# A change to a kernel

A Trainium2 kernel in Tile. Each change is traced through the code before it is run; then its result is given, and at the end why.

## The inputs

From the reference program:

~~~python
D_MODEL = 1024
BATCH = 1
SEQ = 1024
DEPTH = 1
GM_WIDTH = D_MODEL
GM_GROUPS = 8
GM_GROUP_DIM = GM_WIDTH // GM_GROUPS
GM_CHUNK = 128
SSM_D_INNER = 2 * D_MODEL
SSM_HEAD_DIM = 64
SSM_HEADS = SSM_D_INNER // SSM_HEAD_DIM
SSM_GROUPS = 8
SSM_HEADS_PER_GROUP = SSM_HEADS // SSM_GROUPS
SSM_STATE = 128
SSM_CONV = 4
SSM_CHUNK = 128
SSM_CONV_DIM = SSM_D_INNER + 2 * SSM_GROUPS * SSM_STATE
N_BRANCH = 2
SPLITS = (
    GM_WIDTH,
    2 * GM_WIDTH,
    3 * GM_WIDTH,
    3 * GM_WIDTH + SSM_D_INNER,
    3 * GM_WIDTH + SSM_D_INNER + SSM_CONV_DIM,
    3 * GM_WIDTH + SSM_D_INNER + SSM_CONV_DIM + SSM_HEADS,
    3 * GM_WIDTH + SSM_D_INNER + SSM_CONV_DIM + SSM_HEADS + D_MODEL,
)
N_IN = 3 * GM_WIDTH + SSM_D_INNER + SSM_CONV_DIM + SSM_HEADS + N_BRANCH * D_MODEL
EPS = 1e-6
kernel_name = "hybrid_gmlp_ssd_gated_merge"
_drawn_inputs = setup_inputs
def setup_inputs(seed: int = 0) -> dict:
    key = jax.random.key(seed)
    ks = jax.random.split(key, 24)
    nrm = jax.random.normal
    L, D = DEPTH, D_MODEL
    dt0 = jnp.exp(jax.random.uniform(ks[10], (L, SSM_HEADS), minval=np.log(1e-3), maxval=np.log(1e-1)))
    return {
        "x": nrm(ks[0], (BATCH, SEQ, D), jnp.float32),
        "c": nrm(ks[1], (BATCH, D), jnp.float32),
        "ada_w": nrm(ks[2], (L, D, 3 * D), jnp.float32) * D ** -0.5,
        "ada_b": 0.01 * nrm(ks[3], (L, 3 * D), jnp.float32),
        "norm_w": 1.0 + 0.1 * nrm(ks[4], (L, D), jnp.float32),
        "w_in": nrm(ks[5], (L, D, N_IN), jnp.float32) * D ** -0.5,
        "gm_ln_w": 1.0 + 0.1 * nrm(ks[6], (L, GM_WIDTH), jnp.float32),
        "gm_ln_b": 0.01 * nrm(ks[7], (L, GM_WIDTH), jnp.float32),
        "gm_ws": nrm(ks[8], (L, GM_GROUPS, GM_CHUNK, GM_CHUNK), jnp.float32) * GM_CHUNK ** -0.5,
        "gm_bs": 1.0 + 0.1 * nrm(ks[9], (L, GM_GROUPS, GM_CHUNK), jnp.float32),
        "conv_w": nrm(ks[11], (L, SSM_CONV, SSM_CONV_DIM), jnp.float32) * SSM_CONV ** -0.5,
        "conv_b": 0.01 * nrm(ks[12], (L, SSM_CONV_DIM), jnp.float32),
        "dt_bias": dt0 + jnp.log(-jnp.expm1(-dt0)),
        "a_log": jnp.log(jax.random.uniform(ks[13], (L, SSM_HEADS), minval=1.0, maxval=16.0)),
        "d_skip": 1.0 + 0.1 * nrm(ks[14], (L, SSM_HEADS), jnp.float32),
        "ssm_norm_w": 1.0 + 0.1 * nrm(ks[15], (L, SSM_D_INNER), jnp.float32),
        "w_proj_a": nrm(ks[16], (L, GM_WIDTH, D), jnp.float32) * GM_WIDTH ** -0.5,
        "w_proj_b": nrm(ks[17], (L, SSM_D_INNER, D), jnp.float32) * SSM_D_INNER ** -0.5,
        "w_out": nrm(ks[18], (L, D, D), jnp.float32) * D ** -0.5,
        "final_norm_w": 1.0 + 0.1 * nrm(ks[19], (D,), jnp.float32),
    }
def setup_inputs(seed=0):
    import zlib
    import numpy as np
    out = dict(_drawn_inputs(seed))
    spreads = {}
    factors = {'ada_b': 5.493,
     'gm_ln_w': 3.422,
     'gm_ln_b': 39.527,
     'conv_b': 24.003,
     'd_skip': 20.294,
     'gm_bs': 2.72}
    for name, (base, spread) in spreads.items():
        noise = np.random.default_rng([zlib.crc32(name.encode()), seed]).standard_normal(out[name].shape)
        drawn = base * np.exp(spread * noise) if base else spread * noise
        out[name] = __import__('jax').numpy.asarray(drawn.astype(out[name].dtype))
    for name, factor in factors.items():
        out[name] = (out[name] * factor).astype(out[name].dtype)
    return out
~~~

## The kernel

This version passes the check below. Parts that the changes do not touch are left out, as marked.

~~~python
from contextlib import ExitStack
import concourse.bass as bass
import concourse.tile as tile
from concourse import mybir
from concourse._compat import with_exitstack
from concourse.masks import make_identity
F32 = mybir.dt.float32
F32R = mybir.dt.float32r
I32 = mybir.dt.int32
AF = mybir.ActivationFunctionType
ALU = mybir.AluOpType
PSUM = bass.MemoryType.PSUM
# ... lines 13 to 18 left out
NG = 8
HPG = 4
# ... lines 21 to 35 left out
):
# ... lines 37 to 83 left out
    def rsqrt(dst, v, tmp):
        V.tensor_scalar(dst.bitcast(I32), v.bitcast(I32), -0.5, float(0x5F3759DF),
                        op0=ALU.mult, op1=ALU.add)
        for _ in range(3):
# ... lines 88 to 108 left out
    hpool = tc.tile_pool(name="hpool", bufs=1, reuse_waits="tile")
# ... lines 110 to 112 left out
    for nm in BN:
        bop[nm] = [[hp.tile([P, 512], F32R, name=f"{nm}{v}{k}", tag=f"{nm}{v}{k}") for k in range(4)] for v in "hl"]
    KS = (0, 4, 1, 5, 2, 6, 3, 7)
# ... lines 116 to 119 left out
    def ax(name, tag="pm"):
        return psum0.tile([P, 512], F32, name=name, tag=tag, bufs=2 if tag == "px" else 1)
# ... lines 122 to 134 left out
    with tc.tile_pool(name="p0", bufs=1, reuse_waits="tile") as p0:
        pxs = {(0, 0): ax("px0_0", "px")}
# ... lines 137 to 156 left out
        at = 0
# ... lines 158 to 190 left out
        def warm(n):
            for _ in range(n):
# ... lines 193 to 221 left out
        def transposes(n, h):
            k = KS[n]
            px = pxs[n, h] if n + h == 0 else ax(f"px{n}_{h}", "px")
            for i in range(4):
                tp(px[:, i * P : (i + 1) * P], xt[4 * h + i][:, k * P : (k + 1) * P], ident)
            pxs[n, h] = px
        def rows_of_h(n, h):
            k, md, px = KS[n], mds[n], pxs[n, h]
# ... lines 230 to 238 left out
            if n + h:
                for t in (hh, hf):
                    pin(A.activation(t, px, AF.Identity, scale=md[:, 1:2], bias=md[:, 0:1]))
            else:
                pin(V.tensor_scalar(hf, px, md[:, 1:2], md[:, 0:1], op0=ALU.mult, op1=ALU.add))
# ... lines 244 to 313 left out
        for _ in range(6):
# ... lines 315 to 323 left out
        for _ in range(2):
# ... lines 325 to 330 left out
        for _ in start:
# ... lines 332 to 337 left out
                transposes(n, b)
                if n % 2 == 0:
                    dt_products(k)
                modulation(n)
                if n % 2:
                    t_sum(k, 2)
                    t_sum(k, 3)
                rows_of_h(n, a)
                if n % 2 == 0:
                    t_sum(k, 0)
                rows_of_h(n, b)
                if n % 2:
                    t_part(k, "t3")
                    t_part(k, "t2")
                else:
                    t_sum(k, 1)
            if n == 2:
                return {
                    4: lambda: (transposes(1, 1), rows_of_h(1, 1), matvec(n)),
                    8: lambda: (transposes(n, a), second()),
                }
            return {2: lambda: (matvec(n), transposes(n, a)), 7: second}
        def between(n, at):
            if n == KT - 1 and at == 6:
                dt_products(3)
            elif at == 2 and n > 1:
                k = (n - 2) // 2
                if n % 2:
                    t_part(k, "t4")
                else:
                    t_part(k, "t1")
        for n in range(1, KT):
            todo = prepare(n + 1) if n + 1 < KT else {}
            for at, _ in enumerate(first_products(n), 1):
                if at == 1 and n + 2 < KT:
                    load_aw(n + 2)
                    load_w0(n + 2)
                if at in todo:
                    todo[at]()
                if at == 2 and n < KT - 1:
                    split_w0(n + 1)
                between(n, at)
    wpool = tc.tile_pool(name="wpool", bufs=1, reuse_waits="tile")
    wp = wpool.__enter__()
    wspool = tc.tile_pool(name="wspool", bufs=1, reuse_waits="tile")
    wsp = wspool.__enter__()
    gmpool = tc.tile_pool(name="gmpool", bufs=1, side="right", reuse_waits="tile")
    gm = gmpool.__enter__()
    gxpool = tc.tile_pool(name="gxpool", bufs=1, side="right", reuse_waits="tile")
    gx = gxpool.__enter__()
    def first_gate(i):
        sg = wide(f"sg{i}")
        for h in range(2):
            A.activation(sg[:, h * 512 : (h + 1) * 512], accs[i][h], AF.Tanh, scale=0.5)
        later(2 + i, store, th_d[i * P : (i + 1) * P, :], sg)
    def small_parameters():
        load(dtb, dt_bias.to_broadcast([P, NH]))
        load(abc, a_log.to_broadcast([P, NH]))
        load(dsk, d_skip.to_broadcast([P, NH]))
        pkb = wide("pkb").rearrange("p (i q) -> p i q", q=P)
        G.memset(pkb[:, 0], 0.0)
        at = 0
        for src, n in [(conv_b, 32), (ssm_norm_w, 16), (gm_ln_w, 8), (gm_ln_b, 8)]:
            load(pkb[at : at + n, 0], src[0].rearrange("(r q) -> r q", q=P))
            at += n
        load(pkb[:, 1], conv_w[0].rearrange("k (i q) -> (k i) q", q=P))
        later(4, small_parameters2, pkb)
    def small_parameters2(pkb):
        pp = bank("pp1")
        for i in range(2):
            tp(pp[:, i * P : (i + 1) * P], pkb[:, i], ident)
        for i in range(2):
            V.tensor_copy((par2, cwt)[i], pp[:, i * P : (i + 1) * P])
        for hh in range(2):
            part = slice(hh * HD, (hh + 1) * HD)
            V.tensor_copy(dskt[part, :], dsk.rearrange("p (i h) -> p i h", h=2)[part, :, hh])
    def first_dt():
        dtt = wide("dtt")[:, 0:512]
        pin(V.tensor_copy(dtt, pd))
        later(2, store, dt_d, dtt)
    def bank(name):
        if pairs_done:
            pairs_done.append(name)
            if len(pairs_done) % 4 == 2:
                return psum.tile([P, 512], F32, name=name, tag="px", bufs=2)
        return psum.tile([P, 512], F32, name=name, tag="bk", bufs=6)
    tasks = []
    slot = [0]
    def later(delay, f, *a):
        tasks.append((slot[0] + delay, f, a))
    def run_tasks():
        slot[0] += 1
        due = [t for t in tasks if t[0] <= slot[0]]
        for t in due:
            tasks.remove(t)
            t[1](*t[2])
    def wt(name, tag, bufs, dt=F32R):
        return (wsp if tag == "ws" else wp).tile([P, 512], dt, name=name, tag=tag, bufs=bufs)
    def pair_weights(name, c1, c2):
        a = {}
        for nm, col, k0 in (("11", c1, 0), ("21", c2, 0), ("22", c2, 4), ("12", c1, 4)):
            a[nm] = t = wt(f"a{nm}{name}", "ws", 8, F32)
            load(t.rearrange("p (k c) -> p k c", k=4),
                 w_in[k0 * P : (k0 + 4) * P, col : col + P].rearrange("(k p) c -> p k c", p=P))
        s1, s2, s4 = (wt(f"s{i}{name}", "ws", 8, F32) for i in (1, 2, 4))
        s3 = a["21"]
        parts = {"p1": a["11"], "p5": s1, "p6": s2, "p3": s4, "p2": a["12"], "p7": s3, "p4": a["22"]}
        ops = {}
        def parts_of(*nms):
            for nm in nms:
                if nm not in ops:
                    ops[nm] = wt(f"{nm}{name}h", "wh", 8), wt(f"{nm}{name}l", "wl", 8)
                (hi, lo), t = ops[nm], parts[nm]
                A.copy(hi, t)
                V.tensor_sub(lo, t, f32(hi))
        V.tensor_add(s1, s3, a["22"])
        V.tensor_sub(s2, s1, a["11"])
        V.tensor_sub(s4, a["12"], s2)
        V.tensor_sub(s3, a["11"], s3)
        parts_of("p1", "p5", "p6", "p3", "p2", "p7", "p4")
        return ops
    def product(ps, l, bn, first=True):
        (lh, ll), (rh, rl) = l, bop[bn]
        for n, (lw, r) in enumerate(((lh, rh), (lh, rl), (ll, rh))):
            for k in range(4):
                pin(PE.matmul(ps, lw[:, k * P : (k + 1) * P], r[k], start=first and n + k == 0,
                              stop=n == 2 and k == 3, skip_group_check=not first))
        run_tasks()
    pending, pairs_done = [], []
    def pair(name, ops, done1, done2, after=None, whole=False):
        keep = pin if name in first_c1 and not p2r else lambda i: i
        after = after or (lambda n: None)
        def out(f, *a):
            with tc.high_priority():
                keep(f(*a))
        def p2():
            pz = bank(f"z{name}")
            product(pz, ops["p2"], "b21")
            out(V.tensor_add, c1[:, 0:512], c1[:, 0:512], pz)
        px = psum.tile([P, 512], F32, name=f"x{name}", tag="px", bufs=2)
        product(px, ops["p1"], "b11")
        c1 = first_c1.pop(name) if name in first_c1 else wide(f"c1{name}")
        out(A.copy, c1[:, 0:512], px)
        after(0)
        py = bank(f"y{name}")
        product(py, ops["p5"], "t1")
        c2 = wide(f"c2{name}") if p2r else None
        p5 = c2[:, 512:1024] if p2r else gm.tile([P, 512], F32, name=f"p5{name}", tag="p5")
        out(A.copy, p5, py)
        after(1)
        if pending:
            pending.pop()()
        product(px, ops["p6"], "t2", False)
        out(A.copy, c1[:, 512:1024], px)
        after(2)
        product(py, ops["p3"], "b22", False)
        out(V.tensor_add, c1[:, 512:1024], c1[:, 512:1024], py)
        after(3)
        if not whole:
            p2()
            after(4)
            done1(c1)
        product(px, ops["p7"], "t3", False)
        c2 = c2 or wide(f"c2{name}")
        if p2r:
            out(V.tensor_add, c2[:, 512:1024], p5, px)
        else:
            out(A.copy, c2[:, 512:1024], px)
# ... lines 506 to 510 left out
        def p4():
            product(px, ops["p4"], "t4", False)
            out(A.copy, c2[:, 0:512], px)
# ... lines 514 to 530 left out
    def dt_part1a(dtt, sm1, sm2):
# ... lines 532 to 536 left out
        pt = bank("pdtt")
# ... lines 538 to 572 left out
    def dt_part2(dth, adt):
        n = NCH * NH
        pa = bank("pacs")
# ... lines 576 to 583 left out
    def dt_part3():
        act = wide("act")[0:NH, :]
        for q in range(2):
            pt = bank(f"pact{q}")
# ... lines 588 to 601 left out
    def mix_weights2(wsn):
        nonlocal wst
        wst = gx.tile([P, NG, P], F32, name="wst", tag="wst")
        for q in range(2):
            pw = bank(f"pw{q}")
# ... lines 607 to 618 left out
    def mix_weights4(one, hi, lo):
        for q in range(2):
            pr = bank(f"prs{q}")
# ... lines 622 to 645 left out
    def gate_part3(gb, one, hi, lo):
        for n in range(2):
            pg = bank(f"pg{n}")
            ns = slice(n * 512, (n + 1) * 512)
            for m, t in enumerate((hi, lo)):
                mm(pg, one, t[:, ns], m == 0, m == 1)
            V.tensor_add(gb[:, ns], pg, gb[:, ns])
# ... lines 653 to 683 left out
    def wb_load(i):
        k, j = halves_b[i]
        wbr[i] = raw = pre.tile([P, 4, 2 * P], F32, name=f"wbr{i}", tag="wbr")
        for k0, t in ((k, raw[:, 0:4:3]), (k + KT, raw[:, 1:3])):
            load(t, w_proj_b[k0 * P : (k0 + 1) * P, :].rearrange("p (b j c) -> p j b c", b=2, j=2)[:, j])
    def wb_parts(i, name, at, n, t):
        hl = pre.tile([P, n, 2, 2 * P], F32R, name=f"{name}{at}_{i}", tag=name)
# ... lines 691 to 699 left out
    def wb_sums(i):
        raw = wbr.pop(i)
# ... lines 702 to 708 left out
    def v_block():
        V_OPS = (("p1", "b11", "x"), ("p5", "t1", "y"), ("p6", "t2", "x"), ("p3", "b22", "y"), ("p7", "t3", "x"),
                 ("p2", "b21", "y"), ("p4", "t4", "x"))
        units = [(nm, k) for nm, _, _ in V_OPS for k in range(4)]
        kept, wops, pair_of = {}, {}, {}
        early = 6
        def quadrant(nm, k):
            r, c = {"11": (0, 0), "21": (0, 1), "22": (4, 1), "12": (4, 0)}[nm]
            w = wt(f"av{nm}_{k}", "ws", 8, F32)
# ... lines 718 to 724 left out
        def operands(u):
            nm, k = units[u]
            q = pair_of.pop(u)
# ... lines 728 to 735 left out
            elif nm == "p3":
                t = kept.pop(k)
# ... lines 738 to 746 left out
        live, loaded = [0], [0]
        def ahead():
            while loaded[0] < len(units) and live[0] + (2 if units[loaded[0]][0] in ("p5", "p7") else 1) <= 8:
# ... lines 750 to 759 left out
        ps = {"x": [psum.tile([P, 512], F32, name=f"vx{j}", tag="px", bufs=2) for j in range(2)]}
        ps["x"] += [bank(f"vx{j}") for j in (2, 3)]
# ... lines 762 to 774 left out
        def emptied(nm):
            with tc.high_priority():
# ... lines 777 to 789 left out
        for u, (nm, k) in enumerate(units):
            _, bn, pn = V_OPS[u // 4]
            if u == 4:
                ps["y"] = [bank(f"vy{j}") for j in range(4)]
# ... lines 794 to 799 left out
            for i, n, j in at:
                (bh, bl), (wh, wl) = (bop[bn][v][units[i][1]] for v in range(2)), wops[i]
# ... lines 802 to 804 left out
            if u:
                wops.pop(u)
# ... lines 807 to 814 left out
            if k == 3:
                emptied(nm)
                if nm == "p3":
                    ps["y"] = [bank(f"vz{j}") for j in range(4)]
# ... lines 819 to 832 left out
    def mix(g):
        vn = vns.pop(g)
        ya = wide(f"ya{g}")
        gs = slice(g * P, (g + 1) * P)
        for q in range(2):
            pm = bank(f"mix{g}_{q}")
            for i in range(4):
                ch = 4 * q + i
                mm(pm[:, i * P : (i + 1) * P], vn[:, ch * P : (ch + 1) * P], wst[:, g, :])
            V.scalar_tensor_tensor(
                ya[:, q * 512 : (q + 1) * 512].rearrange("p (a b) -> p a b", a=4),
                pm.rearrange("p (a b) -> p a b", a=4), lnw[:, g : g + 1],
                bsb[:, gs].unsqueeze(1).to_broadcast([P, 4, P]), op0=ALU.mult, op1=ALU.add)
        vns[g] = ya
    def zg_done(g):
        def done(cz):
            A.activation(cz, cz, AF.Silu)
            V.tensor_mul(vns[g], cz, vns[g])
        return done
    def u_done(g):
        def done(cu):
            A.activation(cu, cu, AF.Gelu_apprx_tanh)
            V.tensor_mul(cu, cu, vns[g])
            store(ya_d[g], cu)
        return done
    def conv_done(i, g, r):
        def done(cc):
            ac = wide(f"ac{i}")
            A.activation(ac, cc, AF.Identity, scale=conv_wt[:, 3, i : i + 1], bias=conv_bt[:, i : i + 1])
            for s in (1, 2, 3):
                V.scalar_tensor_tensor(ac[:, s:], cc[:, : S - s], conv_wt[:, 3 - s, i : i + 1], ac[:, s:],
                                       op0=ALU.mult, op1=ALU.add)
            A.activation(ac, ac, AF.Silu)
            store(s_d[g][:, :, r, :], ac.rearrange("p (s t) -> p s t", s=4))
        return done
    def z_done(g, j):
        def done(cz):
            A.activation(cz, cz, AF.Silu)
            store(s_d[g][:, :, 4 + j, :], cz.rearrange("p (s t) -> p s t", s=4))
        return done
    def gate_done(i):
        def done(cg):
            A.activation(cg, cg, AF.Tanh, scale=0.5)
            store(th_d[i * P : (i + 1) * P, :], cg)
        return done
    def gcol(i):
        return (COL_GA if i < 8 else COL_GB) + (i % 8) * P
    jobs = []
    convs = []
    for g in range(NG):
        convs.append((f"cb{g}", COL_XBC + (24 + g) * P, COL_XBC + (16 + g) * P,
                      conv_done(24 + g, g, 0), conv_done(16 + g, g, 1), None))
        convs.append((f"x{g}", COL_XBC + 2 * g * P, COL_XBC + (2 * g + 1) * P,
                      conv_done(2 * g, g, 2), conv_done(2 * g + 1, g, 3), None))
    light = []
    for g in range(NG):
        light.append((f"z{g}", COL_Z + 2 * g * P, COL_Z + (2 * g + 1) * P, z_done(g, 0), z_done(g, 1), None))
    gpairs = []
    for i in range(2, 16, 2):
        gpairs.append((f"g{i}", gcol(i), gcol(i + 1), gate_done(i), gate_done(i + 1), None))
    for g in range(NG):
        jobs.append(convs.pop(0))
        jobs.append((f"uz{g}", COL_ZG + g * P, COL_U + g * P, zg_done(g), u_done(g), g))
    light = [p for q in zip(light, gpairs[:5] + [None] * 3) for p in q if p]
    while convs:
        jobs.append(convs.pop(0))
        for _ in range(1 if len(convs) in (1, 4, 7) else 2):
            jobs.append(light.pop(0))
    tail = gpairs[5:]
    def fac(t, g, s):
        return t.rearrange("p (c h) -> p c h", h=NH)[:, 2 * s : 2 * s + 2, HPG * g : HPG * (g + 1)]
    NSET = 5
    nstep = [0]
    work, last, posts = [], {}, []
    def link(key, f):
        if key in last:
            with tc.issue_after(last[key]):
                i = f()
        else:
            i = f()
        last[key] = i.ins
        return i
    def beside_step():
        for w in work:
            if w[0] <= slot[0]:
                work.remove(w)
                w[1](*w[2:])
# ... lines 920 to 926 stand in the diff
            nstep[0] += 1
            pool, b = (p2r, 2) if n < 2 else (p2q, NSET - 2)
            dcy = pool.tile([P, HPG, 2, P], F32, name=f"dcy{nm}", tag="dcy", bufs=b)
            load(dcy.rearrange("p h i l -> p (h i l)"),
                 acs_d[g, s].rearrange("h t -> (h t)").unsqueeze(0).to_broadcast([P, HPG * 256]))
            sl = pool.tile([P, 6, 256], F32, name=f"sl{nm}", tag="sl", bufs=b)
            load(sl, s_d[g][:, s])
            if n < 2:
                ea = p2r.tile([P, 2, 256], F32, name=f"ea{nm}", tag="ea", bufs=2)
            else:
                ea = turn(ea_r, f"ea{nm}", F32).rearrange("p (j t) -> p j t", j=2)
            self.pre[s] = (sl, dcy, ea)
        def mask(self, s):
            sl, dcy, ea = self.pre[s]
            for hh in range(2):
                link("A", lambda: A.activation(ea[hh * HD : (hh + 1) * HD],
                                               dcy.rearrange("p (j e) i l -> p e j (i l)", e=2)[hh * HD : (hh + 1) * HD, hh],
                                               AF.Exp))
            d8 = dcy.rearrange("p h i l -> p (h i) l")
            link("G", lambda: G.affine_select(out=d8, in_=d8, compare_op=ALU.is_ge, fill=-1e30, base=0,
                                pattern=[[0, 2 * HPG], [1, P]], channel_multiplier=-1))
        def decay(self, s):
            dcy, sub = self.pre[s][1], fac(nacs, self.g, s)
            for i in range(2):
                for h in range(HPG):
                    link("A", lambda: A.activation(dcy[:, h, i, :], dcy[:, h, i, :], AF.Exp,
                                                   bias=sub[:, i, h : h + 1]))
        def prep(self, s):
            g, nm = self.g, f"{self.g}_{s}"
            sl, dcy, ea = self.pre[s]
            px, pc = bank(f"px{nm}"), bank(f"pc{nm}")
            for i in range(2):
                tsl = slice(i * P, (i + 1) * P)
                mm(pc[:, i * P : (i + 1) * P], sl[:, 1, tsl], sl[:, 0, tsl])
                tp(pc[:, 256 + i * P : 256 + (i + 1) * P], sl[:, 1, tsl], ident)
                tp(px[:, i * 256 : i * 256 + P], sl[:, 2, tsl], ident)
                tp(px[:, i * 256 + P : i * 256 + 256], sl[:, 3, tsl], ident)
            x4 = px.rearrange("p (i h w) -> p i h w", i=2, h=HPG)
            xs = []
            d3 = dcy.rearrange("p h i l -> p h (i l)")
            link("V", lambda: V.tensor_tensor(d3, d3, pc[:, 0:256].unsqueeze(1).to_broadcast([P, HPG, 256]), op=ALU.mult))
            for v, f in (("xd", dthq), ("xe", dde)):
                t = p2x.tile([P, 512], F32, name=f"{v}{nm}", tag=v, bufs=3)
                link("V", lambda: V.tensor_tensor(t.rearrange("p (i h w) -> p i h w", i=2, h=HPG), x4,
                                    fac(f, g, s).unsqueeze(3).to_broadcast([P, 2, HPG, HD]), op=ALU.mult))
                xs.append(t)
# ... lines 973 to 990 stand in the diff
            for i in range(2 if two else 1):
                mm(sp[:, i * 256 : (i + 1) * 256], bn[:, i * P : (i + 1) * P], xe[:, i * 256 : (i + 1) * 256])
            self.add_state(s, 0, sp)
            if two:
                self.mul_state(s, 1)
            y1 = turn(y1_r, f"y1{nm}", F32).rearrange("p (j t) -> p j t", j=2)
            for j in range(2):
                link("V", lambda: V.scalar_tensor_tensor(y1[:, j], sl[:, 2 + j], dskt[:, 2 * g + j : 2 * g + j + 1],
                                           yi[:, j * 256 : (j + 1) * 256], op0=ALU.mult, op1=ALU.add))
            self.y[s] = y1
            if two:
                self.add_state(s, 1, sp)
        def mul_state(self, s, i):
            n = order.index((self.g, s))
            self.next = (st1[n % 2], st2[n % 3])[i]
            if self.st is not None:
                v3 = lambda t: t.rearrange("p (h w) -> p h w", h=HPG)
                link("G", lambda: G.tensor_mul(v3(self.next), v3(self.st),
                                 fac(cd, self.g, s)[:, i].unsqueeze(2).to_broadcast([P, HPG, HD])))
        def add_state(self, s, i, sp):
            if self.st is None:
                self.mul_state(s, i)
                link("V", lambda: V.tensor_copy(self.next, sp[:, 0:256]))
            else:
                link("V", lambda: V.tensor_add(self.next, self.next, sp[:, i * 256 : (i + 1) * 256]))
            self.st = self.next
            self.sts.append(self.st)
        def back(self, s):
            sl = self.pre[s][0]
            yn = bank(f"yn{self.g}_{s}")
            for i in range(2):
                if self.sts[i] is not None:
                    for j in range(2):
                        mm(yn[:, j * 256 + i * P : j * 256 + (i + 1) * P], self.sts[i][:, j * P : (j + 1) * P],
                           sl[:, 0, i * P : (i + 1) * P])
            self.evacuate(s, self.y.pop(s), yn)
            if s % 2:
                self.post(s // 2)
        def evacuate(self, s, y1, yn):
            g, nm = self.g, f"{self.g}_{s}"
            sl, ea = self.pre[s][0], self.pre[s][5]
            if s % 2 == 0:
                self.yz[s // 2] = p2r.tile([P, 2, 512], F32, name=f"yz{nm}", tag="w4", bufs=4)
            yz = self.yz[s // 2][:, :, (s % 2) * 256 : (s % 2 + 1) * 256]
            m = turn(ym_r, f"ym{nm}", F32).rearrange("p (j t) -> p j t", j=2)
            t0 = 0 if s else P
            link("V", lambda: V.tensor_tensor(m[:, :, t0:], yn.rearrange("p (j l) -> p j l", j=2)[:, :, t0:], ea[:, :, t0:],
                                op=ALU.mult))
            link("G", lambda: G.tensor_add(y1[:, :, t0:], y1[:, :, t0:], m[:, :, t0:]))
            link("G", lambda: G.tensor_mul(yz, y1, sl[:, 4:6]))
        def post(self, q):
            g = self.g
            for j in range(2):
                store(yb_d[2 * g + j][:, q * 512 : (q + 1) * 512], self.yz[q][:, j])
            yz = self.yz[q]
            if g < NG - 2 or q == 0:
                later(8, self.squares, q, [yz[:, j] for j in range(2)])
            else:
                later(3, self.late_squares)
        def late_squares(self):
            self.late = [turn(r, f"lq{self.g}{j}", F32) for j, r in enumerate((ym_r, y1_r))]
            for j in range(2):
                link("A", lambda: A.activation(self.late[j], self.yz[1][:, j], AF.Square))
            later(1, self.late_sum)
        def late_sum(self):
            link("G", lambda: G.tensor_add(self.late[0], self.late[0], self.late[1]))
        def squares(self, q, sq):
            for j in range(2):
                link("A", lambda: A.activation(sq[j], sq[j], AF.Square))
            work.append((slot[0] + 3, self.sum, q, sq))
        def sum(self, q, sq):
            link("G", lambda: G.tensor_add(sq[0], sq[0], sq[1]))
            later(2, posts.append, (self, q, sq[:1]))
        def post2(self, q, sq):
            g = self.g
            late = g >= NG - 2 and q
            pq, row = rows_bank[0](f"pq{g}_{q}"), (cwt, tri)[g % 2]
            for i in range(4):
                mm(pq[32 * i : 32 * i + 32, 0:P], ones[:, 0:32], sq[0][:, i * P : (i + 1) * P])
            keep = pin if late else lambda i: i
            with tc.high_priority():
                keep(V.tensor_scalar(row, pq[:, 0:P], 1.0 / 256, EPS, op0=ALU.mult, op1=ALU.add))
            keep((nc.gpsimd if late else nc.scalar).dma_start(ms_d[g][:, q * 512 : (q + 1) * 512].rearrange("o (i p) -> (o i) p", p=P),
                                     row[0:P:32, :]))
            if q == 1 and not late:
                later(3, self.post3)
# ... lines 1077 to 1091 left out
    groups = [Group(g) for g in range(NG)]
    rows_bank = [bank]
    order = [(2 * r + j, s) for r in range(NG // 2) for s in range(4) for j in range(2)]
    done_f, done_m, done_d = [0], [0], [0]
    def fetch(n):
        while done_f[0] < min(n, len(order)):
            g, s = order[done_f[0]]
            groups[g].fetch(s)
            done_f[0] += 1
    def masks(n):
        while done_m[0] < min(n, len(order)):
            g, s = order[done_m[0]]
            groups[g].mask(s)
            done_m[0] += 1
    def decays(n):
        while done_d[0] < min(n, len(order)):
            g, s = order[done_d[0]]
            groups[g].decay(s)
            done_d[0] += 1
    def start_ssd():
        fetch(2)
        for n in range(2):
            later(3 + 5 * n, masks, n + 1)
            later(4 + 5 * n, decays, n + 1)
            g, s = order[n]
            later(13 + n, groups[g].prep, s)
# ... lines 1118 to 1127 left out
    def take(name, tag=None, dt=F32R):
        return hp.tile([P, 512], dt, name=name, tag=tag or room.pop(0))
    def ring(n):
        return [room.pop(0) for _ in range(n)], [0]
    def turn(r, name, dt=F32R):
        tags, at = r
        at[0] += 1
        return take(name, tags[(at[0] - 1) % len(tags)], dt)
    def ya_load(k):
        ya_tags[k] = tags = [room.pop(0) for _ in range(4)]
# ... lines 1138 to 1148 left out
    def wa_load(dd):
        war[dd] = []
        for i in range(2):
            wr = turn(war_r[0], f"wa{dd}_{i}", F32)
# ... lines 1153 to 1155 left out
    def wa_block(dd):
        was[dd] = []
        for i, wr in enumerate(war.pop(dd)):
            wh, wl = turn(wah_r[0], f"wah{dd}_{i}"), turn(wal_r[0], f"wal{dd}_{i}")
# ... lines 1160 to 1165 left out
    def beside(n):
# ... lines 1167 to 1169 left out
        elif n == 1:
# ... lines 1171 to 1173 left out
            more = [room.pop(0) for _ in range(2)]
# ... lines 1175 to 1186 left out
    held = []
    NPRE = 16
    pre = None
    p2r = ps1 = psum = None
# ... lines 1191 to 1193 left out
        ps1 = tc.tile_pool(name="ps1", bufs=1, space=PSUM, reuse_waits="tile")
# ... lines 1195 to 1197 left out
    for n, (name, _, _, d1, d2, g) in enumerate(todo):
        if n == 0:
            later(5, stats)
        if n == NPRE:
            gxpool.__exit__(None, None, None)
            prepool = tc.tile_pool(name="prepool", bufs=1, side="right", reuse_waits="tile")
            pre = prepool.__enter__()
# ... lines 1205 to 1209 left out
        if n == len(jobs):
            while tasks:
# ... lines 1212 to 1215 left out
            p2rpool = tc.tile_pool(name="p2r", bufs=1, side="right", reuse_waits="tile")
# ... lines 1217 to 1222 left out
            wspool.__exit__(None, None, None)
            p2xpool = tc.tile_pool(name="p2x", bufs=1, side="right", reuse_waits="tile")
            p2x = p2xpool.__enter__()
            start_ssd()
        if g is not None:
            later(1 if g else 3, mix, g)
            if g + 1 < NG:
                later(7, mix_load, g + 1)
        if n + 1 == len(todo):
            pair(name, ops, lambda t: held.append((d1, t)), lambda t: held.append((d2, t)), beside, True)
        else:
            pair(name, ops, d1, d2, None, n == len(jobs) - 1)
        ops = nxt
    wpool.__exit__(None, None, None)
    p2qpool = tc.tile_pool(name="p2q", bufs=1, side="right", reuse_waits="tile")
    p2q = p2qpool.__enter__()
    def proj_a():
        for dd in range(KT):
            if dd + 2 < KT:
                wa_load(dd + 2)
            ths, pms = [], []
            for h in range(2):
                th = turn(tha_r, f"tha{dd}_{h}", F32)
                load(th, th_d[dd * P : (dd + 1) * P, h * 512 : (h + 1) * 512])
                ths.append(th)
                pms.append(bank(f"pma{dd}_{h}"))
            for k in range(KT):
                wh, wl = was[dd][k // 4]
                yh, yl = yas[k]
                ks = slice(k % 4 * P, (k % 4 + 1) * P)
                for n, (lw, r) in enumerate(((wh, yh), (wh, yl), (wl, yh))):
                    for h in range(2):
                        mm(pms[h], lw[:, ks], r[h], k + n == 0, k == KT - 1 and n == 2)
                    yield
                if k == 1 and dd + 1 < KT:
                    wa_block(dd + 1)
                elif k == (3 if dd else 5) and dd + 1 < KT:
                    wa_lows(dd + 1)
            keep = pin if dd == KT - 1 else lambda i: i
            for h in range(2):
                keep(V.scalar_tensor_tensor(ths[h], ths[h], 1.0, pms[h], op0=ALU.add, op1=ALU.mult))
            for h in range(2):
                keep(nc.scalar.dma_start(mt_d[dd][:, h * 512 : (h + 1) * 512], ths[h]))
    for r in (war_r, wah_r, wal_r):
        r[0][0].extend(room.pop(0) for _ in range(2))
    tha_r, ea_r, y1_r, ym_r = (ring(c) for c in (4, 3, 2, 2))
    st_tag = room.pop(0)
    st = take("st", st_tag, F32)
    st1 = [st[:, 0:256], st[:, 256:512]]
    st2 = [pool.tile([P, 256], F32, name=f"st2{i}", tag=f"st{i}") for i, pool in enumerate((p2x, p2q, p2q))]
    fetch(4)
    wa_load(1)
    fetch(5)
    while tasks:
        run_tasks()
    pairs_done.append("")
    for k in (6, 7):
        ya_operand(k)
    masks(3)
    decays(3)
    for f, t in held:
        f(t)
    masks(4)
    fill = proj_a()
    left = [3 * KT * KT]
    def draw(n):
        for _ in range(n):
            left[0] -= next(fill, 1) is None
    def item(f, s):
        with tc.high_priority():
            f(s)
        run_tasks()
    def ahead_of(n):
        with tc.high_priority():
            decays(n + 3)
            if n + 1 < len(order) and order[n + 1][1]:
                groups[order[n + 1][0]].mul_state(order[n + 1][1], 0)
            for _ in range(1 if n < 29 else 2):
                beside_step()
            masks(n + 4)
# ... lines 1303 to 1331 stand in the diff
        return [psb.tile([P, 512], F32, name=f"{name}{j}", tag=f"b{c}{j}") for j in range(4)]
    big_r = [0]
    def big(name, dt=F32):
        pool, tag, b = ((p2r, "dcy", 2), (p2q, "dcy", 3), (p2q, "dcy", 3), (p2q, "dcy", 3), (p2r, "w4", 4),
                        (p2r, "w4", 4), (p2r, "dcy", 2), (p2r, "w4", 4), (p2r, "w4", 4))[big_r[0] % 9]
        big_r[0] += 1
        return pool.tile([P, S], dt, name=name, tag=tag, bufs=b)
    tags_of = {}
    def slot_tile(name, dt=F32):
        tag = room.pop(0)
        t = hp.tile([P, 512], dt, name=name, tag=tag)
        tags_of[name] = tag
        return t
    def give(name):
        room.append(tags_of.pop(name))
    n_gate = [0]
    def gate_slot(name):
        n_gate[0] += 1
        pool, tag, b = ((p2x, "xd", 3), (p2x, "xe", 3), (p2r, "ea", 2), (p2x, "xd", 3), (p2x, "xe", 3), (p2x, "xd", 3),
                        (p2x, "xe", 3), (p2r, "ea", 2))[n_gate[0] % 8]
        return pool.tile([P, 512], F32, name=name, tag=tag, bufs=b)
    first, rest = room[:3], room[10:21]
    del room[10:21], room[:3]
    rb_r, bh_r, bl_r = (([first[n]] + [rest.pop(0) for _ in range(c)], [0]) for n, c in enumerate((3, 4, 4)))
    yt, rbs = {}, {}
    def y_load(n, h):
        hs = slice(h * 512, (h + 1) * 512)
        if n % 2 == 0:
            rbs[n // 2, h] = rb = turn(rb_r, f"rb{n}_{h}", F32)
            load(rb, rs_d[n // 2][:, hs].to_broadcast([P, 512]))
        yt[n, h] = t = slot_tile(f"yn{n}_{h}")
        load(t, yb_d[n][:, hs])
    def y_norm(n, h):
        t = yt[n, h]
        V.scalar_tensor_tensor(t, t, snw[:, n : n + 1], rbs[n // 2, h], op0=ALU.mult, op1=ALU.mult)
    units = [(nm, k) for nm in ("p1", "p3", "p6", "p5", "p7", "p2", "p4") for k in range(KT)]
    aops, bops, raws = {}, {}, {}
    fresh = {"p1": (0, 0), "p3": (KT, 1), "p6": (0, 1), "p2": (KT, 0)}
    def loads(u):
        nm, k = units[u]
        if nm in fresh:
            n, h = fresh[nm]
            y_load(n + k, h)
        aops[u] = t = big(f"{nm}a{k}", F32R).rearrange("p (v c) -> p v c", v=2)
        if nm in WB:
            load(f32(t), wb_d[k][:, WB[nm]])
        else:
            raws[u] = raw = gate_slot(f"{nm}r{k}") if nm == "p1" else slot_tile(f"{nm}r{k}")
            n = k if nm == "p1" else KT + k
            load(raw, w_proj_b[n * P : (n + 1) * P, 0:512])
    def operands(u):
        nm, k = units[u]
        if nm in fresh:
            n, h = fresh[nm]
            y_norm(n + k, h)
        b11, b12 = yt[k, 0], yt.get((k, 1))
        b21, b22 = yt.get((KT + k, 0)), yt.get((KT + k, 1))
        t = {"p1": b11, "p2": b21, "p5": b12, "p3": b22, "p6": b22, "p7": b11, "p4": b21}[nm]
        if nm == "p6":
            V.tensor_sub(b22, b22, b12)
        elif nm == "p5":
            V.tensor_sub(b12, b12, b11)
        elif nm == "p7":
            V.tensor_sub(b11, b22, b11)
        hi, lo = turn(bh_r, f"{nm}bh{k}"), turn(bl_r, f"{nm}bl{k}")
        keep = pin if u < 4 else lambda i: i
        keep(A.copy(hi, t))
        keep(V.tensor_sub(lo, t, f32(hi)))
        bops[u] = hi, lo
        if nm == "p3":
            V.tensor_add(b22, b22, b11)
        if nm not in WB:
            a, raw = aops[u], raws.pop(u)
            keep(A.copy(a[:, 0], raw))
            keep(V.tensor_sub(a[:, 1], raw, f32(a[:, 0])))
        if nm == "p5":
            give(f"yn{k}_1")
        elif nm == "p7":
            give(f"yn{k}_0")
        elif nm == "p2":
# ... lines 1412 to 1416 left out
    def multiply(u, ps):
        nm, k = units[u]
        first = nm in ("p1", "p5", "p2", "p3")
        a, (bh, bl) = aops.pop(u), bops.pop(u)
# ... lines 1421 to 1426 left out
    def gate_load(b, h):
        hs = slice(h * 512, (h + 1) * 512)
        th, ma = gate_slot(f"tg{b}_{h}"), gate_slot(f"ma{b}_{h}")
# ... lines 1430 to 1433 left out
    def place(name):
        if not places and m_sl:
            pool, b = m_sl.pop(0)
            t = pool.tile([P, 3, 512], F32R, name=f"m{name}", tag="sl", bufs=b)
            places.extend(t[:, i] for i in range(3))
        return (places.pop(0), None) if places else (slot_tile(name, F32R), name)
# ... lines 1440 to 1447 left out
    def split(nm, j, last=True):
        t, name = raw.pop((nm, j)) if last else raw[nm, j]
# ... lines 1450 to 1456 left out
    def merged(b, h, c, name):
        th, ma = gates.pop((b, h))
# ... lines 1459 to 1462 left out
        nm = (("a11", "a21"), ("a12", "a22"))[b // 4][h]
# ... lines 1464 to 1468 left out
        elif nm == "a11":
            split(nm, j, False)
            raw["s3", j] = raw.pop(("a21", j))
            s3 = raw["s3", j][0]
            V.tensor_sub(s3, dst, s3)
            raw["s2", j] = raw.pop(("a11", j))
# ... lines 1475 to 1483 left out
    def wo_split(nm, j):
        hi, t = place(f"wh{nm}{j}"), wor.pop((nm, j))
# ... lines 1486 to 1498 left out
    draw(left[0] - 8)
    groups[6].post2(1, groups[6].late[:1])
    for u in range(LOAD):
# ... lines 1502 to 1504 left out
        if u == 3:
            draw(left[0] - 3)
            groups[7].post2(1, groups[7].late[:1])
    draw(left[0] + 1)
    room.extend(tag for k in (KT - 2, KT - 1) for tag in ya_tags[k])
    for tags, _ in (war_r[0], wah_r[0], wal_r[0], tha_r):
# ... lines 1511 to 1519 left out
    for u, (nm, k) in enumerate(units):
# ... lines 1521 to 1529 left out
        if nm == "p1" and k == 2:
            for tags, _ in (y1_r, ym_r):
                room.extend(tags)
        if nm == "p1" and k in (1, 4):
            for late in groups[NG - 2 :]:
                late.post4() if k == 4 else late.post3()
            if k == 1:
                for late in groups[NG - 2 :]:
# ... lines 1538 to 1546 left out
        if nm in ("p7", "p2", "p4") and k % 2 == (nm != "p4"):
            merged(*more.pop(0))
        if k == KT - 1:
            for j in range(4):
                with tc.high_priority():
                    if nm in ("p1", "p3", "p5"):
                        t = slot_tile(f"{nm}_{j}")
# ... lines 1554 to 1570 left out
    def inv_root(n, w):
# ... lines 1572 to 1576 left out
        for _ in range(3):
# ... lines 1578 to 1581 left out
    def out_products(ps, nm, bn, j, t, cs, first):
        tsl = slice(t * P, (t + 1) * P)
        (ah, al), (bh, bl) = opa[nm, j], [p[0] for p in opb[bn, j]]
# ... lines 1585 to 1587 left out
    def used(nm, bn, j):
        for p in freed.pop((nm, j)) + opb.pop((bn, j)):
            leave(p)
    def collect(t, c, ps, done):
        cs = slice(c * 512, (c + 1) * 512)
        r = rows[t]
        with tc.high_priority():
# ... lines 1595 to 1622 left out
    for nm, bn, pn, first, t0, c, done in PRODUCTS:
# ... lines 1624 to 1637 left out
        if nm == "a11":
            for j in range(4):
                for t in range(4):
                    out_products(ps[t], nm, bn, j, t, whole, first)
                used(nm, bn, j)
# ... lines 1643 to 1650 left out
        for t in range(4):
            for j in range(4):
                out_products(ps[t], nm, bn, j, t, whole, first)
                if t == 3:
                    used(nm, bn, j)
# ... lines 1656 to 1659 left out
            if nm == "s4":
                with ExitStack() as behind:
                    if t == 3:
                        behind.enter_context(tc.issue_after(last["split"]))
# ... lines 1664 to 1726 left out
~~~

## The check

Each version is built for the chip and then run in the instruction-level simulator with its race detector on. The run must end, and the outputs must be finite and agree with the reference within bounds. A version can fail by a data race, a semaphore race, a deadlock, NaN or inf, wrong values, a read of memory that it has not written, or a refusal by the build. The simulator fills memory that was never written with NaN and refuses most reads of bytes that still belong to an earlier tile. Tile gives a tile its slot at its first write; tiles of one tag take their slots in the order in which the code first writes them, while other ready work may be reordered; a deadlock over slots is found when the kernel is built.

## Change 1, to the kernel above

~~~diff
--- before.py
+++ after.py
@@ -920,7 +920,7 @@
                 return
     class Group:
         def __init__(self, g):
-            self.g, self.pre, self.st, self.yz, self.y = g, {}, None, {}, {}
+            self.g, self.pre, self.st, self.yz, self.y, self.yi = g, {}, None, {}, {}, {}
         def fetch(self, s):
             g, nm = self.g, f"{self.g}_{s}"
             n = nstep[0] % NSET
@@ -973,18 +973,18 @@
             bn = p2x.tile([P, 256], F32, name=f"bn{nm}", tag="bn", bufs=3)
             link("A", lambda: A.copy(bn, pc[:, 256:512]))
             self.pre[s] = (sl, dcy, bn, xs[0], xs[1], ea)
-        def front(self, s):
-            g, nm = self.g, f"{self.g}_{s}"
-            sl, dcy, bn, xd, xe, ea = self.pre[s]
-            yi = bank(f"yi{nm}")
+        def inner(self, s):
+            dcy, xd = self.pre[s][1], self.pre[s][3]
+            self.yi[s] = yi = bank(f"yi{self.g}_{s}")
             for i in range(2):
                 for h in range(HPG):
                     j, hh = h // 2, h % 2
                     mm(yi[hh * HD : (hh + 1) * HD, j * 256 + i * P : j * 256 + (i + 1) * P],
                        xd[:, i * 256 + h * HD : i * 256 + (h + 1) * HD], dcy[:, h, i, :])
-            while posts:
-                p, q, sq = posts.pop(0)
-                p.post2(q, sq)
+        def front(self, s):
+            g, nm = self.g, f"{self.g}_{s}"
+            sl, _, bn, _, xe, _ = self.pre[s]
+            yi = self.yi.pop(s)
             sp = bank(f"sp{nm}")
             two = s < NCH // 2 - 1
             self.sts = [self.st]
@@ -1303,29 +1303,43 @@
     def step(n, *fs):
         for f in fs:
             item(getattr(groups[order[n][0]], f), order[n][1])
-    draw(6)
-    for n in range(2):
-        step(n, "front")
-        ahead_of(n)
-        draw(10)
-    for n in range(len(order)):
-        if n > 1:
-            step(n, "front")
-            ahead_of(n)
-            draw(6 if n == 2 else 4 + n % 2)
+    def strips():
+        while posts:
+            p, q, sq = posts.pop(0)
+            p.post2(q, sq)
+    def inners(*ns):
+        with tc.high_priority():
+            for n in ns:
+                groups[order[n][0]].inner(order[n][1])
+            strips()
+    def behind(n):
         step(n, "back")
         if n == 1:
             draw(4)
         if n + 2 < len(order):
             step(n + 2, "prep")
         fetch(n + 6)
+    draw(6)
+    for n in range(2):
+        inners(n)
+        step(n, "front")
+        ahead_of(n)
+        draw(10)
+    for n in range(2):
+        behind(n)
+    for n in range(2, len(order)):
+        if n % 2 == 0:
+            draw(3)
+            inners(n, n + 1)
+        step(n, "front")
+        ahead_of(n)
+        draw(4 if n % 2 else 3 if n == 2 else 2)
+        behind(n)
     while tasks or work or posts:
         draw(2)
         run_tasks()
         beside_step()
-        while posts:
-            p, q, sq = posts.pop(0)
-            p.post2(q, sq)
+        strips()
     room.extend(ea_r[0] + [st_tag])
     room.extend(tag for k in range(KT - 2) for tag in ya_tags[k])
     def banks(name, c):
~~~

### Trace

1. Hunks in order.
 - `Group.__init__` gains a dict `self.yi`.
 - `front` is divided. `inner(s)` takes the `yi` bank and its eight matmuls and reads `pre[s][1]` (decay times scores) and `pre[s][3]` (`xd`). `front` pops `yi`, and the posts loop leaves it.
 - The driver gains `strips`, `inners` and `behind`. From n=2 the `inner` of n and n+1 are issued together at even n. Draw counts move, and the final loop calls `strips()`.
 - Touched: PSUM tags `px` (2 slots) and `bk` (6) through `bank`, the rotation `len(pairs_done) % 4 == 2`, and how long `xd`, `dcy`, `w4`, `cwt` and `tri` stay in use.

2. Names and operands. `prep` ends with `self.pre[s] = (sl, dcy, bn, xs[0], xs[1], ea)`, so index 1 is `dcy` and index 3 is `xd`. `front` unpacks six names and uses `sl`, `bn`, `xe`. `yi` is keyed by s inside one group, set by `inner` and popped once. The matmuls have the same operands as before, fp32 from SBUF into PSUM.

3. Is `prep` done before `inners(n, n+1)`? At n=2, `behind(0)` does prep(2) and `behind(1)` does prep(3). At n=16, prep(16) is in `behind(14)` and prep(17) in `behind(15)`. At n=30, prep(30) and prep(31) are in `behind(28)` and `behind(29)`; `if n + 2 < len(order)` stops there. `decays(n + 3)` in `ahead_of` precedes each of these preps. Every read finds its writer.

4. `xd` has `bufs=3`. When prep(n+2) writes for even n, inner(n) and inner(n+1) are already in the code, so readers release sooner than before. `dcy` likewise: `inner` is its last use. No new wait comes from these.

5. Does the state order hold? `front(n)`, `ahead_of(n)`, `back(n)` keep their order, and for n=0,1 both fronts still come before both backs. `self.sts` is per group, and neighbours n and n+1 belong to two groups. `mul_state`, `add_state` and the `link` chains on V and A are issued in the same order.

6. Posts timing. `item` still calls `run_tasks` three times per trip, and `inners` does not, so the slot value is 3n after front(n), 3n+1 after back, 3n+2 after prep. `post` in back(n) gives `later(8, ...)`, so squares run at 3n+8. `work` is due at 3n+11, met in `ahead_of(n+4)` if no older entry of `work` is still due, and `later(2, posts.append, ...)` then lands at 3n+14, the end of trip n+4. Odd-s backs are n = 2, 3, 6, 7 and so on. n=2 was posted at front 7 and now at 8; n=3 stays at 8; n=6 goes from 11 to 12.

7. Is a `w4` slot needed before that later `post2`? `yz` is made in back at n = 0, 1, 4, 5, then 8, 9. `inners(8, 9)` runs `strips` before `behind(8)`, so the readers of the two oldest tiles precede in code the tiles that need those slots. Trip 12 repeats this. For n=26 the end skips preps 32 and 33, and its entry is appended in trip 31 after front, so it falls to the last `while` in both versions. Closed for these trips.

8. `post2` writes `(cwt, tri)[g % 2]` and DMAs it out. Where two calls now stand together they have different g parity; the next use of each row is ordered by tile dependencies. `post3` and `post4` are left out, so their own buffers cannot be counted.

9. Draws. Old total: 6+20+4+6+75+56 = 167. New: 6+20+4+45+3+28+60 = 166 of `3 * KT * KT` = 192. The later `draw(left[0] - 8)` absorbs the difference.

10. PSUM slots, assuming no unseen bank calls. After `pairs_done.append("")`, call k is `px` when k % 4 == 1. Start: pma0 are k=1 (`px`), 2; yi0 3, sp0 4, yi1 5 (`px`), sp1 6, pma1 7 and 8, yn0 9, px2 10, pc2 11, yn1 12, px3 13, pc3 14, yi2 15, yi3 16, sp2 17. Carrying on with the 24 yields per dd: pma2 are 32, 33 (`px`), yi8 47, yi9 48, pq 49 and 50, sp8 51; pma4_0 is 93 (`px`), taken at draw 97 in trip 16.

11. Can two held tiles fill `px`? With two posts, `yi(n)`, `yi(n+1)`, pq, pq, `sp(n)` puts `sp` four calls after `yi`, so both can be `px`. Trip 20: yi20 is 117 (`px`), sp20 is 121 (`px`). At that point draws stand at 115, and pma4_0 is emptied at draw 121, so pma4_0 and yi20 occupy both slots. yi20 is released by the `y1` op, linked on V behind `add_state(s, 0, sp)`, which needs sp20. So sp20 can only take pma4_0's slot, and that tile's last products come later in the code.

12. Is it a cycle? The remaining pma4 products read `was[4]` and `yas[6..7]`, made earlier. They need no sp20, no yi20 and no linked V op. The evacuation `keep(V.scalar_tensor_tensor(...))` has `keep = lambda i: i` for dd=4 and is not linked. They are ready work and may be reordered ahead of the waiting sp20; their tile already has its slot. Nothing printed pins them, though `mm` itself is left out. The evacuation then frees the slot.

13. The same shape recurs: pma6_1 is 161 (`px`), yi28 165, sp28 169. Draws stand at 151, and pma6 empties at 169, so 17 groups must run ahead, with `was[6]` prepared by `wa_block` and `wa_lows` during dd=5. dd=6 is still not pinned. In trip 24 yi24 is 141, but pma5 is 126, 127, both `bk`, so the second slot is free.

14. Other `px` neighbours. In dd=2, yi6 (37) is followed by px8 (41), after front(6) has read it in code; sp10 (61) and sp11 (65) are likewise in order. For `bk`, at most two pma, two yi, two pq and short-lived tiles compete; pq is emptied at high priority by an unlinked V op, and so is the pma pair. No linked cycle appears there.

15. Bank hazards: `yi` keeps a whole bank until `y1` reads it, and no second tile shares it, so the page on PSUM finds no pair of engines colliding beyond what Tile orders. The `first_mm` clearing also stays inside its own bank.

16. Weighing: values, reads and the state order are unchanged. The riskiest new access is sp20's first write (and sp28's) while pma and yi hold both `px` slots; it is closed by `keep = pin if dd == KT - 1 else lambda i: i` and the independent pma products, provided `mm` does not fix PE order. A build-time deadlock is the fault to fear. The forecast is a pass.

Verdict before the run: it passes the check (chance of passing: 66 in 100).

### Result

The version deadlocked.

~~~text
DeadlockException: Deadlock detected!
Tile wah6_1_10263 (needed by I-10265, InstTensorCopy from kernel.py::1160) is waiting for a slot of tag 't1h3' of pool 'hpool' (bufs=1); all of that tag's slots are held by wah4_1_9333.
Tile sp4_2_10016 (needed by I-10017, InstMatmult from kernel.py::66) is waiting for a slot of tag 'px' of pool 'ps1' (bufs=2); all of that tag's slots are held by pma4_0_9657, yi4_2_9984.
Tile sl7_0_10076 (needed by I-10077, InstDMACopy from kernel.py::72) is waiting for a slot of tag 'sl' of pool 'p2r' (bufs=2); all of that tag's slots are held by sl4_2_9640, sl5_2_9745.
If the tiles on a line above must be live at the same time, raise bufs= for their tag or give some of them another tag.
  line 1736, in kernel: with _tile.TileContext(nc, schedule_with_timeline_sim=True) as tc:
~~~

## Trying a fix

Step 11 found it: both `px` slots sit with pma4_0 and yi4_2 (n=20) when sp4_2 needs one. The message shows that pma4's last products did not pass the waiting sp4_2. `yi` therefore has to stay off `px`; the `wah6_1` and `sl7_0` lines most likely only follow.

~~~diff
--- before.py
+++ after.py
@@ -976,5 +976,6 @@
         def inner(self, s):
             dcy, xd = self.pre[s][1], self.pre[s][3]
-            self.yi[s] = yi = bank(f"yi{self.g}_{s}")
+            pairs_done.append("")
+            self.yi[s] = yi = psum.tile([P, 512], F32, name=f"yi{self.g}_{s}", tag="bk", bufs=6)
             for i in range(2):
                 for h in range(HPG):
~~~

Every `yi` now takes `bk`, and the call count still advances, so all other tiles keep their tags. At most one `pma` then holds `px` for long, leaving a slot for tiles emptied before the next one. On `bk`, two `pma` and two `yi` leave two slots for `pq`, `sp`, `yn` or the `prep` pair. The added risk is pressure on those six slots, or a left-out bank user; a hidden second fault seems less likely. Chance of passing: 84 in 100.

The patched version passed the check.

The run confirms that with `yi` kept off `px` the build finds no deadlock and the outputs pass; no chip ran it. The patch cures the fault and keeps the paired `inners`. It gives up the `px` turns of `yi` and leans on six `bk` slots. That `yi` "has to stay off `px`" says too much: the run shows that this is enough, not that it is the only way. The first line of the message bears out that the last products of `pma4` were not all scheduled: `wah4_1`, which the products for k from 4 to 7 read, still holds its slot. What kept them behind `sp4_2` is not printed, since `mm` is left out.

## Why change 1 failed

The rule comes from how Tile hands out slots: a tile waits at its first write until a slot of its tag is free, so the release of at least one holder must not depend on that write or on work held behind it. `link("V", ...)` puts the `y1` op, which frees `yi`, behind the `add_state` that reads `sp`. Before the change, `yi`, at most one `pq` and `sp` were at most two calls apart, so a rotation of four never gave both `px`.

On a chip. The build stops while the instructions are being ordered, so no program exists and nothing reaches a chip.

The trace in hindsight. Step 12 went wrong. It closed the cycle with "They are ready work and may be reordered ahead of the waiting sp20". That assumed the later products of `pma4_0` could overtake on the tensor queue, because their operands are ready and no printed line pins them, although step 12 itself notes that `mm` is left out. The line `keep = pin if dd == KT - 1 else lambda i: i`, on which step 12 also leans, frees the evacuation and says nothing of the matmuls.

The printed code did show the danger: `sp` stands before the remaining `draw` calls, inside `high_priority`, with both slots held and the release of the `yi` tile linked behind it.

Step 13 closes the same shape at `sp28` by the same argument. The build stopped before that could be judged, and in the patched version `yi28` takes `bk`. Step 14 also has the `pma` pair emptied at high priority, but its evacuation is issued from `draw`, which the printed calls place outside `tc.high_priority()`. Step 16 rests on step 12 and falls with it. The draw counts of step 9 and the 115 of step 11 recount correctly.

To carry over. When a change moves allocations that share a rotating tag, recount the distance between each pair where one tile's release waits on the other. If the tag's other slot is held by a tile whose last use comes later in the code, do not close the cycle on permitted reordering before checking that nothing holds that use behind the waiting write.
